# A change to a kernel

A Trainium2 kernel in raw Bass. Each change is traced through the code before it is run; then its result is given, and at the end why.

## The inputs

From the reference program:

~~~python
D_MODEL = 1024
BATCH = 1
SEQ = 1024
DEPTH = 2
D_MIX = D_MODEL
A_WIDTH = D_MIX // 2
A_GROUPS = 8
A_GDIM = A_WIDTH // A_GROUPS
CHUNK = 128
B_HEADS = 8
HEAD_DIM = (D_MIX - A_WIDTH) // B_HEADS
B_WIDTH = B_HEADS * HEAD_DIM
IDX_HEADS = 8
IDX_DIM = HEAD_DIM
TOPK_MAX = 256
Q_BLOCK = 128
ROPE_THETA = 10000.0
LN_EPS = 1e-5
ALPHA = (2.0 * DEPTH) ** 0.25
BETA = (8.0 * DEPTH) ** -0.25
SPLITS = (A_WIDTH, A_WIDTH, A_WIDTH, B_WIDTH, HEAD_DIM, HEAD_DIM, B_WIDTH,
          IDX_HEADS * IDX_DIM, IDX_DIM, IDX_HEADS)
D_IN = sum(SPLITS)
SPLIT_POINTS = tuple(int(p) for p in np.cumsum(SPLITS)[:-1])
DEPTH_2 = 1
GRID_W = 64
PLE_DIM = 256
ATT_HEADS = 8
ATT_KV_HEADS = 2
HEAD_DIM_2 = 128
DN_HEADS = 8
DN_DK = 128
DN_DV = 128
CONV_K = 5
CHUNK_2 = 64
EPS = 1e-6
ATT_W = ATT_HEADS * HEAD_DIM_2
KV_W = ATT_KV_HEADS * HEAD_DIM_2
DN_KW = DN_HEADS * DN_DK
DN_VW = DN_HEADS * DN_DV
_drawn_inputs = setup_inputs
def setup_inputs(seed=0):
    out = dict(first_inputs(seed))
    for name, value in second_inputs(seed + 1).items():
        if name != "x":
            out[name + "_2"] = value
    return out
def setup_inputs(seed=0):
    import zlib
    import numpy as np
    out = dict(_drawn_inputs(seed))
    spreads = {}
    factors = {'v_norm_g': 8.0,
     'v_norm_b': 8.0,
     'b_spatial': 8.0,
     'norm_pre_2': 2.885,
     'q_norm_2': 8.0,
     'k_norm_2': 8.0,
     'dn_norm_2': 21.26,
     'norm_post_2': 13.985,
     'ple_norm_2': 18.176}
    for name, (base, spread) in spreads.items():
        noise = np.random.default_rng([zlib.crc32(name.encode()), seed]).standard_normal(out[name].shape)
        drawn = base * np.exp(spread * noise) if base else spread * noise
        out[name] = __import__('jax').numpy.asarray(drawn.astype(out[name].dtype))
    for name, factor in factors.items():
        out[name] = (out[name] * factor).astype(out[name].dtype)
    return out
~~~

## The kernel

This version passes the check below. Parts that the changes do not touch are left out, as marked.

~~~python
from contextlib import ExitStack
import numpy as np
import concourse.bass as bass
from concourse import mybir
F32 = mybir.dt.float32
F32R = mybir.dt.float32r
I32 = mybir.dt.int32
U32 = mybir.dt.uint32
ALU = mybir.AluOpType
ACT = mybir.ActivationFunctionType
AX = mybir.AxisListType.X
P = 128
SEQ = 1024
D = 1024
NT = SEQ // P
KC = D // P
HALF = 512
# ... lines 18 to 21 left out
HEADS = 8
HD = 64
# ... lines 24 to 32 left out
SC_OFF = [0]
# ... lines 34 to 37 left out
QH, KVH = 8, 2
# ... lines 39 to 76 left out
class Core:
    def __init__(self, nc, t, keep):
        self.nc, self.t, self.keep, self.n = nc, t, keep, 0
        self.sems = []
        self.out_stored = [nc.alloc_semaphore(f"out_stored{i}") for i in range(3)]
        self.ps = keep.enter_context(nc.psum_tensor("psum", [P, 8, HALF], F32))
    def sem(self, name):
        self.n += 1
        self.sems.append(self.nc.alloc_semaphore(f"{name}_{self.n}"))
        return self.sems[-1]
    def recycle_semaphores(self):
        self.nc.all_engine_barrier()
        self.nc.clear_and_free_semaphores(self.sems)
        self.nc.all_engine_barrier()
        self.sems = []
    def sb(self, ctx, name, shape, dt=F32, side="left"):
        self.n += 1
        return ctx.enter_context(self.nc.sbuf_tensor(name, shape, dt, side=side))
class Layer:
    def __init__(self, k, ctx):
        l = k.layer
        self.qs = k.sb(ctx, f"qs_{l}", [P, HEADS, SEQ], F32R)
        self.ks = k.sb(ctx, f"ks_{l}", [P, 2, SEQ], F32R)
        self.val = k.sb(ctx, f"val_{l}", [P, NT, 2, HD])
        self.widx = k.sb(ctx, f"widx_{l}", [P, NT, HEADS])
        self.score = k.sb(ctx, f"score_{l}", [P, SC_OFF[-1]])
# ... lines 103 to 119 left out
class Conditioning:
    def __init__(self, k, jobs, wa, homes):
        self.k, self.jobs, self.bufs, self.acc, self.wa = k, jobs, len(wa), homes, wa
        self.pieces = KC * len(jobs)
        self.s_w = [k.sem(f"w_ada{i}") for i in range(len(wa))]
        self.s_zero, self.s_bias, self.s_acc, self.s_col, self.s_kept = (k.sem(n) for n in (
            "acc_zero", "bias_loaded", "accumulated", "mod_columns", "mod_kept"))
# ... lines 127 to 136 left out
        j, kc = divmod(r, KC)
# ... lines 138 to 144 left out
        j, kc = divmod(r, KC)
# ... lines 146 to 163 left out
class FirstTile:
    def __init__(self, k, ctx, l):
        self.k, self.l = k, l
        self.w_qi = k.sb(ctx, f"w_qi_{l}", [P, KC, HALF], side="right")
        self.w_sm = k.sb(ctx, f"w_sm_{l}", [P, KC, SMALL], side="right")
        self.x = k.sb(ctx, f"x_first_{l}", [P, D], side="right")
        self.hf = k.sb(ctx, f"hf_first_{l}", [P, KC, P], side="right")
        self.st = k.sb(ctx, f"st_first_{l}", [P, 2, 6], side="right")
        self.mv = k.sb(ctx, f"mv_first_{l}", [P, 2], side="right")
        self.rs = k.sb(ctx, f"rstd_first_{l}", [P, 1], side="right")
        self.power = k.sb(ctx, f"power_first_{l}", [P, 1], side="right")
        (self.s_x, self.s_w, self.s_st, self.s_mv, self.s_pow, self.s_rstd, self.s_xn, self.s_xT, self.s_hf) = (
            k.sem(n) for n in ("first_loaded", "first_w_loaded", "first_stats", "first_mean_var", "first_pow", "first_rstd",
                               "first_xn", "first_xT", "first_hT"))
    def load_x(self, sp, x_in):
        sp.dma_start(self.x[:, :], x_in[0:P, :]).then_inc(self.s_x, 16)
    def load_w(self, sp):
        w = self.k.t["w_in"][self.l].rearrange("(k p) n -> p k n", p=P)
        sp.dma_start(self.w_qi[:, :, :], w[:, :, QI0:KI0]).then_inc(self.s_w, 16)
        sp.dma_start(self.w_sm[:, :, 0:2 * HD], w[:, :, K0:ZB0]).then_inc(self.s_w, 16)
        sp.dma_start(self.w_sm[:, :, 2 * HD:], w[:, :, KI0:D_IN]).then_inc(self.s_w, 16)
# ... lines 185 to 190 left out
    def rstd(self, pool):
        pool.memset(self.power[:, :], -0.5).then_inc(self.s_pow, 1)
        pool.wait_ge(self.s_mv, 1)
        pool.tensor_scalar(self.rs[:, :], self.mv[:, 1:2], LN_EPS, None, ALU.add).then_inc(self.s_pow, 1)
        pool.wait_ge(self.s_pow, 2)
        pool.tensor_tensor(self.rs[:, :], self.rs[:, :], self.power[:, :], ALU.pow).then_inc(self.s_rstd, 1)
# ... lines 197 to 207 left out
        for kc in range(KC):
# ... lines 209 to 211 left out
class InputsAhead:
    def __init__(self, k, ctx):
        self.k = k
        self.w0 = k.sb(ctx, "fw0", [P, 2, KC, HALF], F32R, side="right")
        self.hs0 = k.sb(ctx, "fhs0", [P, 2, KC, P], F32R, side="right")
        self.x1 = k.sb(ctx, "fx1", [P, D], side="right")
        self.npre = k.sb(ctx, "npre", [P, KC], side="right")
        self.ss = k.sb(ctx, "fss_ahead", [P, 2], side="right")
        self.rs = k.sb(ctx, "frs_ahead", [P, 2], side="right")
        self.power = k.sb(ctx, "fpow_ahead", [P, 1], side="right")
        (self.s_np, self.s_sx, self.s_pow, self.s_rx, self.s_xn, self.s_xT, self.s_hf, self.s_hi, self.s_lo, self.s_st,
         self.s_whi, self.s_wlo) = (k.sem(n) for n in (
             "pre_norm_loaded", "ahead_squares", "ahead_pow", "ahead_rstd", "ahead_xn", "ahead_xT", "ahead_h_float",
             "ahead_h_hi", "ahead_h_lo", "ahead_h_stored", "ahead_w_hi", "ahead_w_lo"))
        self.s_x = [k.sem(f"ahead_x_loaded{i}") for i in range(2)]
        self.s_w = [k.sem(f"ahead_w_loaded{i}") for i in range(4)]
# ... lines 228 to 234 left out
    def load_x(self, sp, n):
        sp.dma_start(self.x[n][:, :], self.k.t["x2"][n * P:(n + 1) * P, :]).then_inc(self.s_x[n], 16)
    def load_w(self, sp, v):
        if v >= 4:
            sp.wait_ge(self.s_wlo, v - 3)
        sp.dma_start(self.raw[v % 4], self.k.t["w_in_2"][0, v * P:(v + 1) * P, AK0:AK0 + HALF]).then_inc(self.s_w[v % 4], 16)
# ... lines 241 to 247 left out
    def square(self, act, n):
        act.wait_ge(self.s_x[n], 16)
        if n:
            act.wait_ge(self.s_sx, n)
        act.activation(self.hf[:, :], self.x[n][:, :], ACT.Square, accum_out=self.ss[:, n:n + 1]).then_inc(self.s_sx, 1)
    def rstd(self, pool, n):
        if n == 0:
            pool.memset(self.power[:, :], -0.5).then_inc(self.s_pow, 1)
        pool.wait_ge(self.s_sx, n + 1)
        pool.tensor_scalar(self.rs[:, n:n + 1], self.ss[:, n:n + 1], 1.0 / D, EPS, ALU.mult, ALU.add).then_inc(self.s_pow, 1)
        pool.wait_ge(self.s_pow, n + 2)
        pool.tensor_tensor(self.rs[:, n:n + 1], self.rs[:, n:n + 1], self.power[:, :], ALU.pow).then_inc(self.s_rx, 1)
# ... lines 260 to 269 left out
        for kc in range(KC):
# ... lines 271 to 282 left out
def stage_conditioning(k, first):
    nc, t, ps = k.nc, k.t, k.ps
    with ExitStack() as ctx:
# ... lines 286 to 292 left out
        turns = k.sb(ctx, "turns", [P, 2, NT, HD // 2])
# ... lines 294 to 298 left out
        block = ctx.enter_context(nc.Block())
# ... lines 300 to 365 left out
def stage_index_inputs(k, l, x_in, h, first):
    nc, t, ps = k.nc, k.t, k.ps
    XB = 2
    with ExitStack() as ctx:
        xb = [first.x[:, :], h.score[:, 0:D]]
# ... lines 371 to 376 left out
        rstd = k.sb(ctx, f"rstd_{l}", [P, NT])
# ... lines 378 to 386 left out
        s_x = [k.sem(f"x_loaded{i}") for i in range(XB)]
# ... lines 388 to 390 left out
        s_hf, s_hi, s_lo = k.sem("hT_float"), k.sem("hT_hi"), k.sem("hT_lo")
# ... lines 392 to 398 left out
        block = ctx.enter_context(nc.Block())
# ... lines 400 to 571 left out
def stage_select(k, l, h, block):
# ... lines 573 to 584 left out
    with ExitStack() as ctx:
        ring = h.qs[:, :, :].rearrange("p r (x n) -> p r x n", x=2)
        RING, STAGING, LEAD, TMP = HEADS, 3, 2, 4
        PRE_RING, PRE, PRE_TILES, LAG = 4, KC, NT // 2, 5
        SLICES = len(CHUNKS) * KC
        pre = k.sb(ctx, f"prering_{l}", [P, PRE_RING, 2, HALF], F32R)
        stg = [k.sb(ctx, f"stg{i}_{l}", [P, HALF]) for i in range(STAGING)]
# ... lines 592 to 609 left out
        s_st = [k.sem(f"stored{i}") for i in range(TMP)]
        s_hi, s_lo, s_used, s_mm, s_ev, s_pre = (k.sem(n) for n in (
# ... lines 612 to 754 left out
        def _(pool):
# ... lines 756 to 770 left out
            def step(bits, i, found):
                r = i if bits is HI_BITS else len(HI_BITS) + i
                last = i == len(bits) - 1
                following = bits[i + 1:i + 3] + [0.0, 0.0]
# ... lines 775 to 883 left out
            dve.wait_ge(s_found, 1)
            dve.tensor_scalar(cand[:, OWN:NB].bitcast(I32), whigh[:, :], -1.0, 32768.0, ALU.mult, ALU.add)
            link(dve.tensor_scalar(kept[:, OWN:NB].bitcast(I32), wlow[:, :], -1.0, 0.5, ALU.mult, ALU.add))
            link(dve.tensor_tensor(cur[:, OWN:NB], cand[:, OWN:NB], kept[:, OWN:NB], ALU.bitwise_or))
            finish(range(OWN, NB))
        done = Store()
        done.s_mm, done.early, done.all = s_mm, PRE_TILES, NT * len(CHUNKS)
# ... lines 891 to 897 stand in the diff
    TILE = (1, 2, 3, 4, 5, 6, 7, 0)
    VT = NT // 2
    scale = float(HD ** -0.5)
    VALUE_SLOTS = 3
    ROWS = GH // 2 * P
    with ExitStack() as ctx:
        zb = [k.sb(ctx, f"zb{i}_{l}", [P, 4, P]) for i in range(2)]
        yb = [k.sb(ctx, f"yb{i}_{l}", [P, 4, P]) for i in range(2)]
        ya = [k.sb(ctx, f"ya{i}_{l}", [P, 4, P]) for i in range(VT)]
        free_bias = k.sb(ctx, f"free_bias_{l}", [P, FREE_BLOCKS * P])
        pm = [k.sb(ctx, f"pm{i}_{l}", [P, SEQ]) for i in range(PM)]
        pT = [k.sb(ctx, f"pT{i}_{l}", [P, NT, 2, GH // 2, P]) for i in range(2)]
        mx = k.sb(ctx, f"mx_{l}", [P, N])
        nm = k.sb(ctx, f"nm_{l}", [P, N])
        rs = k.sb(ctx, f"rs_{l}", [P, N])
        ri = k.sb(ctx, f"ri_{l}", [P, N])
        gq = [k.sb(ctx, f"gq{i}_{l}", [P, HALF]) for i in range(2)]
        sq = [k.sb(ctx, f"gsq{i}_{l}", [P, HEADS, 2, HD]) for i in range(2)]
        cosq = k.sb(ctx, f"gcos_{l}", [P, HEADS, 2, HD // 2])
        sinq = k.sb(ctx, f"gsin_{l}", [P, HEADS, 2, HD // 2])
# ... lines 918 to 927 stand in the diff
        power = k.sb(ctx, f"gpow_{l}", [P, VT])
        s_qk, s_msk, s_nm, s_exp, s_ri, s_T, s_pT, s_pv, s_km, s_zs, s_y, s_ch = (k.sem(n) for n in (
            "scores", "masked", "neg_max", "exps", "inverse_sums", "turned", "turned_kept", "values", "mix_kept",
            "z_times_values", "y_b", "dve_chain"))
        s_in, s_hi, s_lo, s_mv, s_rstd, s_vc, s_vg, s_vn, s_uz, s_wm, s_mix, s_pow = (k.sem(n) for n in (
            "inputs", "q_hi", "q_lo", "mean_var", "rstd", "v_centred", "v_scaled", "v_normed", "u_times_z", "w_masked",
            "mixed", "power"))
# ... lines 935 to 938 left out
        s_bst = [k.sem(f"y_b_stored{i}") for i in range(2)]
        s_ast = [k.sem(f"y_a_stored{i}") for i in range(2)]
# ... lines 941 to 952 left out
        turn_at, extra_at = [6], []
# ... lines 954 to 956 left out
        def q_turn(m):
            return 4 * m if m < 2 else extra_at[HEADS * (m - 2) + 6]
# ... lines 959 to 962 left out
        def _(sp):
            def load_q(m):
                if m >= 2:
                    sp.wait_ge(s_lo, m - 1)
                sp.dma_start(gq[m % 2][:, :], t["pj"][0, :, TILE[m], :]).then_inc(s_q[m % 2], 16)
            def load_zb(i):
                if i >= 2:
                    sp.wait_ge(s_y, 2 * (i - 1))
                cols = slice(TILE[i] * P, (TILE[i] + 1) * P)
                sp.dma_start(zb[i % 2][:, :, :], t["pj_zbT"][:, :, cols]).then_inc(s_zb[i % 2], 16)
# ... lines 973 to 984 left out
            def store_b(i):
                sp.wait_ge(s_y, 2 * (i + 1))
                cols = slice(TILE[i] * P, (TILE[i] + 1) * P)
                sp.dma_start(t["yTd"][:, 4:8, cols], yb[i % 2][:, :, :]).then_inc(s_bst[i % 2], 16)
            def store_a(m):
                sp.wait_ge(s_pT, y_turn(m) + 1)
                sp.dma_start(t["yTd"][:, 0:4, m * P:(m + 1) * P], ya[m % VT][:, :, :]).then_inc(s_ast[m % 2], 16)
            sp.wait_ge(done.s_mm, done.early)
            for i in range(done.TMP):
                sp.wait_ge(done.s_st[i], 16 * (NT // done.TMP))
            load_q(0)
            load_q(1)
            sp.wait_ge(done.s_lo, done.slices)
            sp.dma_start(ws[:, :, :], t["w_spatial"][l].rearrange("g t s -> t g s")).then_inc(s_ws, 16)
            load_q(2)
            sp.wait_ge(done.s_mm, done.all)
            for i in range(done.TMP):
                sp.wait_ge(done.s_st[i], 16 * (done.all // done.TMP))
# ... lines 1003 to 1012 left out
            for i in range(NT):
# ... lines 1014 to 1021 left out
                if i in (2, 5):
                    b = i // 3
                    load_za(VT * b + 2)
                    load_za(VT * b + 3)
                if i in (4, 7):
                    b = i // 3 - 1
                    for j in range(VT):
                        store_a(VT * b + j)
                if i == 4:
# ... lines 1031 to 1040 stand in the diff
            def scores(n):
                p, hd = divmod(n, HEADS)
                i = TILE[p]
                if hd == 0:
                    pe.wait_ge(s_pT, q_turn(p) + 2)
                if n >= 2:
                    pe.wait_ge(s_msk, n - 1)
# ... lines 1048 to 1052 left out
                mm.then_inc(s_qk, 1)
            def turn(u, tiles):
                if u >= 2:
                    pe.wait_ge(s_pT, u - 1)
                for j in range(len(tiles)):
                    mm = pe.transpose(ps[:, 4 + u % 2, j * P:(j + 1) * P], tiles[j], ident)
                mm.then_inc(s_T, 1)
            def turn_probs(n):
                pe.wait_ge(s_exp, n + 1)
                for q, part in enumerate(parts(n // HEADS)):
                    turn(turn_at[n] + q, [pm[n % PM][:, kb * P:(kb + 1) * P] for kb in part])
            def turn_q(m):
                pe.wait_ge(s_lo, m + 1)
# ... lines 1066 to 1072 left out
            def mix(b, j):
                if j == 0:
                    pe.wait_ge(s_wm, 1)
                    pe.wait_ge(s_vn, VT * (b + 1))
# ... lines 1077 to 1083 left out
            def inverse_rows(v):
                pe.wait_ge(s_ri, v + 1)
                if v:
                    pe.wait_ge(s_y, v)
# ... lines 1088 to 1092 left out
            def values(v, slot):
                i = TILE[v // 2]
                if slot == 0:
                    inverse_rows(v)
                    pe.wait_ge(s_pT, turn_at[GH * v + 3] + len(parts(v // 2)))
                for kb in range(slot * (i + 1) // VALUE_SLOTS, (slot + 1) * (i + 1) // VALUE_SLOTS):
                    for b in range(2):
                        mm = pe.matmul(ps[HD * b:HD * (b + 1), 6, 0:ROWS], h.val[:, kb, b, :], pT[v % 2][:, kb, b, :, :],
                                       start=(kb == 0), stop=(kb == i))
                    if kb == i:
                        mm.then_inc(s_pv, 1)
            pe.wait_ge(done.s_ev, done.all - NT + 2)
            turn_q(0)
            pe.wait_ge(s_ws, 16)
            for q in range(2):
                turn(2 + q, [ws[:, g, :] for g in range(4 * q, 4 * q + 4)])
            turn_q(1)
            pe.wait_ge(done.s_ev, done.all)
            for n in range(AHEAD):
                scores(n)
# ... lines 1113 to 1121 stand in the diff
                    turn_y(y_after(n))
                if mix_after(n) is not None:
                    mix(*mix_after(n))
            for slot in range(VALUE_SLOTS):
                values(N // GH - 1, slot)
        @block.scalar
        def _(act):
            def exps(n):
                keys = (TILE[n // HEADS] + 1) * P
# ... lines 1131 to 1133 left out
            def turned(u):
                act.wait_ge(s_T, u + 1)
                return ps[:, 4 + u % 2, :].rearrange("p (b q) -> p b q", b=4)
            def keep_probs(n):
                i, hd = divmod(n, HEADS)
                v = n // GH
                if n % GH == 0 and v >= 2:
                    act.wait_ge(s_pv, v - 1)
                for q, part in enumerate(parts(i)):
                    m = len(part)
                    src = turned(turn_at[n] + q)
                    act.activation(pT[v % 2][:, part[0]:part[0] + m, n % 2, n % GH // 2, :], src[:, 0:m],
                                   ACT.Copy).then_inc(s_pT, 1)
            def keep_q(m):
                for q in range(2):
                    src = turned(q_turn(m) + q)
                    act.activation(h.qs[:, 4 * q:4 * q + 4, TILE[m] * P:(TILE[m] + 1) * P], src, ACT.Copy).then_inc(s_pT, 1)
            def keep_y(m):
                src = turned(y_turn(m))
                if m >= VT:
                    act.wait_ge(s_ast[m % 2], 16 * ((m - VT) // 2 + 1))
                act.activation(ya[m % VT][:, :, :], src, ACT.Copy).then_inc(s_pT, 1)
            keep_q(0)
            for q in range(2):
                src = turned(2 + q)
                act.activation(wmT[:, 4 * q:4 * q + 4, :], src, ACT.Copy).then_inc(s_pT, 1)
# ... lines 1160 to 1201 left out
        def _(dve):
# ... lines 1203 to 1263 left out
            def centre(b, j):
                dve.wait_ge(s_rstd, b + 1)
                dve.tensor_scalar(gv[:, j, :], gv[:, j, :], mv[:, b, j, 0:1], rstd[:, b, j:j + 1],
                                  ALU.subtract, ALU.mult).then_inc(s_vc, 1)
            def times_z(b, j):
# ... lines 1269 to 1271 left out
                dve.tensor_tensor(uz[:, j, :], uz[:, j, :], za[m % 2][:, :], ALU.mult).then_inc(s_uz, 1)
# ... lines 1273 to 1276 left out
            dve.wait_ge(done.s_mm, done.all)
# ... lines 1278 to 1283 left out
            for n in range(N):
# ... lines 1285 to 1287 left out
                if n % GH == GH - 1:
                    invert(n // GH)
                if n >= 2 * GH and n % GH == 0:
                    gate(n // GH - 2)
# ... lines 1292 to 1295 left out
                if i + 2 < NT and hd == 1:
                    rope_sum(i + 2)
                if i in (1, 4) and hd >= 4:
                    v_stats(i // 3, hd - 4)
                if i in (2, 5) and hd < 4:
                    centre(i // 3, hd)
                if i in (2, 5) and hd >= 4:
# ... lines 1303 to 1360 stand in the diff
                if ahead and n == NT:
# ... lines 1362 to 1382 stand in the diff
            for i in range(3):
                sp.wait_ge(s_st[i], 16 * len(range(i, NT, 3)))
            if ahead:
                sp.wait_ge(ahead.s_st, 16)
        @block.tensor
        def _(pe):
            def part(n, kc):
                for x, (a, b) in enumerate(((0, 0), (0, 1), (1, 0))):
                    for half in range(2):
                        mm = pe.matmul(ps[:, 2 * (n % SLOTS) + half, :], ys[n % YS][:, a, kc, :],
                                       w[:, b, kc, half * HALF:(half + 1) * HALF],
# ... lines 1394 to 1399 stand in the diff
                    if kc == 0:
                        pe.wait_ge(s_ylo, n + 1)
                    part(n, kc)
            for n in range(LEAD, NT):
                pe.wait_ge(s_ylo, n + 1)
                if n >= SLOTS:
                    pe.wait_ge(s_g, n - SLOTS + 1)
                for kc in range(KC):
                    part(n, kc)
            if first:
                pe.wait_ge(s_g, NT - SLOTS + 1)
                first.turn(pe)
            if ahead:
                pe.wait_ge(s_g, NT - SLOTS + 1)
                ahead.turn(pe)
# ... lines 1415 to 1424 stand in the diff
                act.wait_ge(s_wl[kc % STAGING], 16 * (kc // STAGING + 1))
                act.activation(w[:, 0, kc, :], stg[kc % STAGING][:, :], ACT.Copy).then_inc(s_whi, 1)
# ... lines 1427 to 1438 stand in the diff
                ahead.scale(act)
        @block.gpsimd
        def _(pool):
# ... lines 1442 to 1449 stand in the diff
                if n + LEAD < NT:
                    y_lo(n + LEAD)
                pool.wait_ge(s_mv, n + 1)
# ... lines 1453 to 1465 stand in the diff
            for kc in range(KC):
                dve.wait_ge(s_whi, kc + 1)
# ... lines 1468 to 1476 stand in the diff
                if n < NT:
                    z = zb[n % 3]
                    if n >= 3:
                        dve.wait_ge(s_st[n % 3], 16 * (n // 3))
                    dve.wait_ge(s_mm, n + 1)
                    dve.tensor_tensor(z[:, :], ps[:, 2 * (n % 4):2 * (n % 4) + 2, :].rearrange("p a b -> p (a b)"),
                                      k.gate[:, l, :], ALU.mult).then_inc(s_g, 1)
                    dve.wait_ge(s_g, n + 1)
                    dve.wait_ge(s_x[n % 2], 16 * (n // 2 + 1))
                    link(dve.scalar_tensor_tensor(z[:, :], xb[n % 2][:, :], float(ALPHA), z[:, :], ALU.mult, ALU.add))
# ... lines 1487 to 1500 left out
def stage_attention_inputs(k, a, ahead):
# ... lines 1502 to 1508 left out
    SLICES, STAGING = CH * KC, 4
    with ExitStack() as ctx:
# ... lines 1511 to 1515 left out
        xb = [k.sb(ctx, "fx0", [P, D]), ahead.x1]
# ... lines 1517 to 1534 left out
        s_x = [k.sem(f"x_loaded{i}") for i in range(2)]
        s_w = [k.sem(f"w_loaded{i}") for i in range(STAGING)]
        s_st = [k.sem(f"h_stored{i}") for i in range(2)]
        block = ctx.enter_context(nc.Block())
# ... lines 1539 to 1545 left out
        def _(sp):
            win = t["w_in_2"][0].rearrange("(k p) n -> p k n", p=P)
            def load_x(n):
                if n >= 3:
                    sp.wait_ge(s_xT, n - 2)
                sp.dma_start(xb[n % 2][:, :], t["x2"][n * P:(n + 1) * P, :]).then_inc(s_x[n % 2], 16)
            def load_w(v):
                c, kc = divmod(v, KC)
                i = v - KC
                if i >= STAGING:
                    sp.wait_ge(s_wlo, i - STAGING + 1)
                sp.dma_start(late[i % STAGING], win[:, kc, COLS[c]:COLS[c] + HALF].rearrange("p (h q) -> p h q", q=P)
                             ).then_inc(s_w[i % STAGING], 16)
# ... lines 1559 to 1581 left out
        def _(pool):
            pool.memset(power[:, :], -0.5).then_inc(s_pow, 1)
            pool.wait_ge(s_pow, 1)
            done = [1]
# ... lines 1586 to 1776 left out
def stage_dense_attention(k, a, branch):
    nc, t, ps = k.nc, k.t, k.ps
    N = NT * QH
# ... lines 1780 to 1782 left out
    with ExitStack() as ctx:
# ... lines 1784 to 1793 left out
        s_qk, s_nm, s_exp, s_ri, s_row, s_rk, s_T, s_pT, s_lo, s_pv, s_o, s_ch = (k.sem(n) for n in (
# ... lines 1795 to 1800 left out
        block = ctx.enter_context(nc.Block())
# ... lines 1802 to 1810 left out
        def _(pe):
            def scores(n):
# ... lines 1813 to 1844 left out
            def values(m, piece):
# ... lines 1846 to 1975 left out
class BranchAhead:
    def __init__(self, k, mem_at):
        row = 4 * SEQ
        at = k.nc.alloc_sbuf_tensor_at
        self.h = [at("ahead_bh_hi", [P, SEQ], F32R, offset=mem_at), at("ahead_bh_lo", [P, SEQ], F32R, offset=mem_at + KC * row)]
        self.h_in = at("ahead_bh_in", [P, SEQ], F32, offset=mem_at + 4 * row)
        self.w_in = at("ahead_bw_in", [P, HALF], F32, offset=mem_at + 5 * row)
        self.w = at("ahead_bw", [P, 2, HALF], F32R, offset=mem_at + (KC - 1) * row)
class MixAhead:
    TILES = 3
    def __init__(self, k, ctx):
        self.ms = [k.sb(ctx, f"mms{i}", [P, 2, KC, P], F32R, side="right") for i in range(self.TILES)]
        self.w0 = k.sb(ctx, "mw0", [P, 2, D], F32R, side="right")
        self.s_mhi, self.s_mlo = k.sem("mix_hi_ahead"), k.sem("mix_lo_ahead")
def stage_branch(k, yT, w_branch, gate_off, silu_off, mix_out, y_in=None, mix_in=None, ahead=None, conv=None, first=None):
# ... lines 1991 to 1994 left out
    RING, STAGING, LEAD, TMP, U = 4, 3, 2, 3, 8
    SLICES = len(kinds) * KC
    DONE = 1 if first else 0
    with ExitStack() as ctx:
# ... lines 1999 to 2001 left out
        stg = [k.sb(ctx, f"bstg{tag}{i}", [P, HALF]) for i in range(STAGING)]
# ... lines 2003 to 2006 left out
        s_y = [k.sem(f"y_loaded{i}") for i in range(2)]
        s_hi, s_lo, s_hhi, s_hlo, s_yhi, s_ylo = (k.sem(n) for n in ("w_hi", "w_lo", "hT_hi", "hT_lo", "y_hi", "y_lo"))
        s_used, s_mm, s_act, s_sm, s_in, s_mul, s_add, s_st = (k.sem(n) for n in (
            "slice_used", "projected", "activated", "silu_used", "mix_loaded", "multiplied", "mixed", "stored"))
        s_chi, s_clo = k.sem("conv_hi_ahead"), k.sem("conv_lo_ahead")
        block = ctx.enter_context(nc.Block())
# ... lines 2013 to 2193 left out
class ConvAhead:
    ROWS, LB = 4 * 3 * HG * D2, 4 * 2 * 16 * HG * 16
    def __init__(self, k, mem_at):
        self.h = k.nc.alloc_sbuf_tensor_at("ahead_h", [P, 2, SEQ], F32R, offset=mem_at + self.ROWS)
        self.w = k.nc.alloc_sbuf_tensor_at("ahead_w", [P, 2, 2, KC * D2], F32R, offset=mem_at + self.ROWS + self.LB)
class Scan:
    def __init__(self, k, ctx, hg):
        def pair(name, *shape):
            return [k.sb(ctx, f"{name}{r}_{hg}", [P, *shape], side="right") for r in range(2)]
        if hg == 0:
            self.jws = k.nc.alloc_sbuf_tensor_at("jws", [P, 2, KC, HG * P // (2 * KC)], F32R,
                                                 offset=k.nc.sbuf_top - 4 * HG * P)
# ... lines 2206 to 2268 left out
def stage_conv(k, hg, hs, d, sc, ahead, block):
# ... lines 2270 to 2277 left out
    with ExitStack() as ctx:
# ... lines 2279 to 2287 left out
        STAGING = 3
# ... lines 2289 to 2329 left out
        def _(sp):
            win = t["w_in_2"][0].rearrange("(k p) n -> p k n", p=P)
            def load_w(c):
                x, h = column(c)
                off = (DQ0, DK0, DV0)[x] + (hg * HG + h) * D2
                if c - BASE >= 2:
                    sp.wait_ge(s_wlo, c - BASE - 1)
                sp.dma_start(wst[c % 2][:, :, :], win[:, :, off:off + D2]).then_inc(s_w[c % 2], 16)
# ... lines 2338 to 2796 left out
        last.column, last.s_mm, last.s_raw, last.s_cv, last.s_T, last.s_vk = C - 1, s_mm, s_raw, s_cv, s_T, s_vk
    return last
def stage_delta(k, hg, d, sc, block, last):
# ... lines 2800 to 2802 left out
    with ExitStack() as ctx:
# ... lines 2804 to 3067 left out
        def _(act):
# ... lines 3069 to 3108 left out
            def square(st):
                i = st - NORMED[0]
                for r in range(2):
                    act.wait_ge(s_o, 2 * st + r + 1)
                    if i:
                        act.wait_ge(s_sum, 2 * (i - 1) + r + 1)
                    act.activation(sq[r][:, :], d.o[:, tile_of(st, r), :, :].rearrange("p h d -> p (h d)"),
                                   ACT.Square).then_inc(s_sq, 1)
# ... lines 3117 to 3274 left out
        def _(dve):
# ... lines 3276 to 3326 left out
            def values(st, r):
# ... lines 3328 to 3433 left out
def stage_mix_out(k, x3, wg, kept):
    nc, t, ps = k.nc, k.t, k.ps
    THREE = ((0, 0), (0, 1), (1, 0))
    LEAD, SLOTS, STAGING, SLICES = kept.TILES, 4, 3, 2 * KC
    FIRST = 2
    with ExitStack() as ctx:
# ... lines 3440 to 3442 left out
        stg = [k.sb(ctx, f"mstg{i}", [P, HALF]) for i in range(STAGING)]
# ... lines 3444 to 3448 left out
        s_np, s_mhi, s_mlo, s_whi, s_wlo, s_mm, s_ss, s_rs, s_y, s_x3, s_pc = (k.sem(n) for n in (
# ... lines 3450 to 3452 left out
        s_x = [k.sem(f"x_loaded{n}") for n in range(NT)]
        s_w = [k.sem(f"w_loaded{i}") for i in range(STAGING)]
        block = ctx.enter_context(nc.Block())
# ... lines 3456 to 3460 left out
        def _(sp):
# ... lines 3462 to 3465 left out
            def load_w(v):
                name = "w_out_2" if v < SLICES else "w_ple_gate_2"
                kc, half = divmod(v % SLICES, 2)
                i = v - FIRST
                if i >= STAGING:
                    sp.wait_ge(s_wlo, i - STAGING + 1)
                sp.dma_start(stg[i % STAGING][:, :], t[name][0].rearrange("(k p) n -> p k n", p=P)
                             [:, kc, half * HALF:(half + 1) * HALF]).then_inc(s_w[i % STAGING], 16)
            def load_x(n):
                sp.dma_start(x3[:, n, :], t["x2"][n * P:(n + 1) * P, :]).then_inc(s_x[n], 16)
# ... lines 3476 to 3519 left out
        def _(act):
# ... lines 3521 to 3528 left out
            def square(n):
                act.wait_ge(s_mm, n + 1)
                if n:
                    act.wait_ge(s_x3, n)
                act.activation(tmp[:, :], ps[:, 2 * (n % SLOTS):2 * (n % SLOTS) + 2, :].rearrange("p a b -> p (a b)"),
                               ACT.Square, accum_out=ss[:, n:n + 1]).then_inc(s_ss, 1)
# ... lines 3535 to 3577 left out
def stage_ple(k, x3, wg):
# ... lines 3579 to 3581 left out
    with ExitStack() as ctx:
# ... lines 3583 to 3593 left out
        s_w, s_pn, s_p, s_whi, s_wlo, s_pT, s_phi, s_plo, s_xT, s_xhi, s_xlo = (k.sem(n) for n in (
# ... lines 3595 to 3597 left out
        s_st = k.out_stored
        block = ctx.enter_context(nc.Block())
# ... lines 3600 to 3692 left out
        def _(dve):
            link = chainer(dve, s_ch)
            def x_lo(n):
                dve.wait_ge(s_xhi, n + 1)
                dve.tensor_tensor(xs[n % 2][:, 1], ps[:, 6:8, :].rearrange("p a (j q) -> p (a j) q", j=4),
                                  xs[n % 2][:, 0].bitcast(F32), ALU.subtract).then_inc(s_xlo, 1)
            x_lo(0)
            for g in range(NT // 2):
                dve.wait_ge(s_phi, g + 1)
                cols = slice(2 * g * P, 2 * (g + 1) * P)
                dve.tensor_tensor(pT[:, 1, :, cols].rearrange("p c (n q) -> p n c q", n=2),
                                  ps[:, g % 2, :].rearrange("p (n c q) -> p n c q", n=2, c=PC),
                                  pT[:, 0, :, cols].bitcast(F32).rearrange("p c (n q) -> p n c q", n=2),
                                  ALU.subtract).then_inc(s_plo, 1)
            x_lo(1)
            dve.wait_ge(s_pn, 16)
            for n in range(NT + 1):
                if n < NT:
                    dve.wait_ge(s_sg, n + 1)
                    dve.wait_ge(s_e, n + 1)
                    if n >= 3:
                        dve.wait_ge(s_st[n % 3], 16 * (n // 3))
# ... lines 3715 to 3726 left out
def build(nc, t):
    keep = ExitStack()
    with keep:
# ... lines 3730 to 3733 left out
        with ExitStack() as first:
            k.modcol = k.sb(first, "modcol", [P, DEPTH, 2 * KC])
            k.gate = k.sb(first, "gate", [P, DEPTH, D])
            k.cond = k.sb(first, "cond", [P, KC])
            k.ropecs = k.sb(first, "ropecs", [P, 2, NT, HD // 2])
            k.rope = k.sb(first, "rope", [P, 2, NT, 2, HD // 2])
            early = ExitStack()
            tile0 = FirstTile(k, early, 0)
            stage_conditioning(k, tile0)
# ... lines 3743 to 3766 stand in the diff
    t = k.t
    with ExitStack() as att:
        a = Store()
        with ExitStack() as qkv:
            branch_ahead = BranchAhead(k, k.nc.sbuf_base)
            a.qT = k.sb(qkv, "q2T", [P, QH, SEQ])
            a.kT = k.sb(qkv, "k2T", [P, KVH, SEQ])
            a.v = k.sb(qkv, "v2", [P, NT, KVH * D2])
            stage_attention_inputs(k, a, inputs)
            early.close()
# ... lines 3777 to 3781 left out
    k.recycle_semaphores()
    mixing = ExitStack()
    with ExitStack() as delta:
# ... lines 3785 to 3791 left out
        with ExitStack() as heads:
# ... lines 3793 to 3797 left out
            for hg in range(DH // HG):
# ... lines 3799 to 3807 left out
                k.recycle_semaphores()
# ... lines 3809 to 3841 left out
~~~

## The check

Each version is built for the chip and then run in the instruction-level simulator with its race detector on. The run must end, and the outputs must be finite and agree with the reference within bounds. A version can fail by a data race, a semaphore race, a deadlock, NaN or inf, wrong values, a read of memory that it has not written, or a refusal by the build. The simulator fills memory that was never written with NaN and refuses most reads of bytes that still belong to an earlier tile.

## Change 1, to the kernel above

~~~diff
--- before.py
+++ after.py
@@ -891,7 +891,7 @@
         done.s_lo, done.slices = s_lo, PRE + SLICES
         done.s_ev, done.s_st, done.TMP = s_ev, s_st, TMP
     return done
-def stage_attend(k, l, h, block, done):
+def stage_attend(k, l, h, block, done, following):
     nc, t, ps = k.nc, k.t, k.ps
     N = NT * HEADS
     PM, AHEAD, GH = 5, 4, 4
@@ -918,10 +918,10 @@
         za = [k.sb(ctx, f"gza{i}_{l}", [P, HALF]) for i in range(2)]
         ws = k.sb(ctx, f"ws_{l}", [P, GROUPS, P])
         gv = k.sb(ctx, f"gv_{l}", [P, VT, HALF])
-        uz = k.sb(ctx, f"guz_{l}", [P, VT, HALF])
         wmT = k.sb(ctx, f"wmT_{l}", [P, GROUPS, P])
         bs = k.sb(ctx, f"bs_{l}", [P, GROUPS])
         vg = k.sb(ctx, f"vg_{l}", [P, 2, A_W])
+        uz = k.sb(ctx, f"guz_{l}", [P, VT, HALF])
         st = k.sb(ctx, f"gst_{l}", [P, VT, 6])
         mv = k.sb(ctx, f"gmv_{l}", [P, 2, VT, 2])
         rstd = k.sb(ctx, f"grstd_{l}", [P, 2, VT])
@@ -1031,10 +1031,17 @@
                     load_u(1)
                     load_za(VT)
                     load_za(VT + 1)
+                if i == 6:
+                    sp.wait_ge(s_lo, NT)
+                    sp.wait_ge(s_T, q_turn(NT - 1) + 2)
+                    following.load_w(sp, range(following.EARLY_W))
+                    sp.wait_ge(s_uz, NT)
+                    for p in range(following.LEAD):
+                        m = following.ORDER[p]
+                        sp.wait_ge(s_ast[m % 2], 16 * (m // 2 + 1))
+                        sp.wait_ge(s_bst[TILE.index(m) % 2], 16 * (TILE.index(m) // 2 + 1))
+                        following.load_y(sp, p)
             store_b(NT - 1)
-            for i in range(2):
-                sp.wait_ge(s_bst[i], 16 * (NT // 2))
-                sp.wait_ge(s_ast[i], 16 * (NT // 2))
         @block.tensor
         def _(pe):
             ident = k.cst[:, C_ID:C_ID + P]
@@ -1113,9 +1120,9 @@
             for n in range(N):
                 if n + AHEAD < N:
                     scores(n + AHEAD)
+                turn_probs(n)
                 if values_after(n) is not None:
                     values(*values_after(n))
-                turn_probs(n)
                 if q_after(n) is not None:
                     turn_q(q_after(n))
                 if y_after(n) is not None:
@@ -1303,58 +1310,92 @@
                     times_z(i // 3, hd - 4)
             for v in range(N // GH - 2, N // GH):
                 gate(v)
-def stage_first_output(k, l, x_in, x_out, first, ahead):
+        following.s_bst, following.s_ast, following.stores = s_bst, s_ast, NT // 2
+        following.s_qk, following.scores, following.s_msk = s_qk, N, s_msk
+        following.s_pv, following.values = s_pv, N // GH
+        following.s_y, following.s_pT, following.turns = s_y, s_pT, turn_at[N]
+class OutputAhead:
+    LEAD, EARLY_W, STAGING = 3, 3, 4
+    ORDER = (1, 2, 3, 0, 4, 5, 6, 7)
+    STG_AT = 4 * (HEADS * SEQ + 2 * SEQ + NT * 2 * HD + NT * HEADS + SC_OFF[-1]) + 4 * (17408 + 512)
+    def __init__(self, k, l, base):
+        self.k, self.l, self.base = k, l, base
+        self.stg = [k.nc.alloc_sbuf_tensor_at(f"ostg{i}_{l}", [P, D], F32, offset=base + self.STG_AT + 4 * D * i)
+                    for i in range(self.EARLY_W)]
+        self.SMALL_AT = self.STG_AT + 4 * D * self.EARLY_W
+        self.yf = [k.nc.alloc_sbuf_tensor_at(f"oyf_early{i}_{l}", [P, KC, P], F32,
+                                             offset=base + self.SMALL_AT + 256 + 4 * D * i) for i in range(self.LEAD)]
+        self.s_wl = [k.sem(f"w_loaded{i}") for i in range(self.STAGING)]
+        self.s_yl = [k.sem(f"early_y_loaded{i}") for i in range(self.LEAD)]
+    def load_w(self, sp, slices):
+        for kc in slices:
+            sp.dma_start(self.stg[kc % self.STAGING][:, :], self.k.t["w_out"][self.l, kc * P:(kc + 1) * P, :]).then_inc(
+                self.s_wl[kc % self.STAGING], 16)
+    def load_y(self, sp, p):
+        m = self.ORDER[p]
+        sp.dma_start(self.yf[p][:, :, :], self.k.t["yTd"][:, :, m * P:(m + 1) * P]).then_inc(self.s_yl[p], 16)
+def stage_first_output(k, l, x_in, x_out, first, ahead, block, begun):
     nc, t, ps = k.nc, k.t, k.ps
     with ExitStack() as ctx:
         w = k.sb(ctx, f"w_out_{l}", [P, 2, KC, D], F32R)
-        STAGING = 4
-        stg = [k.sb(ctx, f"ostg{i}_{l}", [P, D]) for i in range(STAGING)]
-        LEAD, SLOTS = 3, 4
-        YF = YS = 3 if ahead else 4
+        STAGING, LEAD, SLOTS, ORDER = begun.STAGING, begun.LEAD, 4, begun.ORDER
+        YF, YS = 2, 3 if ahead else 4
+        gb = k.sb(ctx, f"ogb_{l}", [P, 2, D])
+        xb = [k.sb(ctx, f"oxb0_{l}", [P, D])]
         yf = [k.sb(ctx, f"oyf{i}_{l}", [P, KC, P]) for i in range(YF)]
-        ys = [k.sb(ctx, f"oys{i}_{l}", [P, 2, KC, P], F32R) for i in range(YS)]
+        ys = [k.sb(ctx, f"oys{i}_{l}", [P, 2, KC, P], F32R) for i in range(3)]
+        zb = [k.sb(ctx, f"ozb{i}_{l}", [P, D]) for i in range(3)]
+        xb.append(k.sb(ctx, f"oxb1_{l}", [P, D]))
+        begun.stg.append(k.sb(ctx, f"ostg3_{l}", [P, D]))
+        stg = begun.stg
+        k.sb(ctx, f"opad_{l}", [P, (begun.base + begun.STG_AT - nc.sbuf_base) // 4])
+        k.sb(ctx, f"oheld_{l}", [P, begun.EARLY_W * D])
+        s_wl = begun.s_wl
         if ahead:
             ahead.lend(stg)
-        s_wl = [k.sem(f"w_loaded{i}") for i in range(STAGING)]
         s_yl = [k.sem(f"y_loaded{i}") for i in range(YF)]
         s_whi, s_wlo, s_yhi, s_ylo = (k.sem(n) for n in ("w_hi", "w_lo", "y_hi", "y_lo"))
-        xb = [k.sb(ctx, f"oxb{i}_{l}", [P, D]) for i in range(2)]
-        zb = [k.sb(ctx, f"ozb{i}_{l}", [P, D]) for i in range(3)]
-        gb = k.sb(ctx, f"ogb_{l}", [P, 2, D])
         st = k.sb(ctx, f"ost_{l}", [P, 2, 6])
         mv = k.sb(ctx, f"omv_{l}", [P, NT, 2])
         rstd = k.sb(ctx, f"orstd_{l}", [P, NT])
         power = k.sb(ctx, f"opow_{l}", [P, 1])
+        assert nc.sbuf_base <= begun.base + begun.SMALL_AT + 256
+        if YS > 3:
+            k.sb(ctx, f"oheld_small_{l}", [P, (begun.base + begun.SMALL_AT + 256 - nc.sbuf_base) // 4])
+            ys.append(k.sb(ctx, f"oys3_{l}", [P, 2, KC, P], F32R))
         s_gb, s_mm, s_g, s_mv, s_rstd, s_pow, s_o, s_ch = (k.sem(n) for n in (
             "gb_loaded", "projected", "gated", "mean_var", "rstd", "pool_chain", "done",
             "dve_chain"))
         s_x = [k.sem(f"x_loaded{i}") for i in range(2)]
         s_st = [k.sem(f"x_stored{i}") for i in range(3)]
-        block = ctx.enter_context(nc.Block())
         @block.sync
         def _(sp):
             def load_y(n):
-                if n >= YF:
+                if n >= LEAD + YF:
                     sp.wait_ge(s_ylo, n - YF + 1)
-                sp.dma_start(yf[n % YF][:, :, :], t["yTd"][:, :, n * P:(n + 1) * P]).then_inc(s_yl[n % YF], 16)
-            for kc in range(KC):
-                if kc < LEAD:
-                    load_y(kc)
+                m = ORDER[n]
+                sp.dma_start(yf[n % YF][:, :, :], t["yTd"][:, :, m * P:(m + 1) * P]).then_inc(s_yl[n % YF], 16)
+            sp.wait_ge(begun.s_pv, begun.values)
+            for kc in range(begun.EARLY_W, KC):
                 if kc >= STAGING:
                     sp.wait_ge(s_wlo, kc - STAGING + 1)
-                sp.dma_start(stg[kc % STAGING][:, :], t["w_out"][l, kc * P:(kc + 1) * P, :]).then_inc(
-                    s_wl[kc % STAGING], 16)
-            for n in range(LEAD, LEAD + 1):
-                load_y(n)
+                begun.load_w(sp, (kc,))
+                if kc == STAGING:
+                    for i in range(2):
+                        sp.wait_ge(begun.s_bst[i], 16 * begun.stores)
+                        sp.wait_ge(begun.s_ast[i], 16 * begun.stores)
+                    load_y(LEAD)
+                    load_y(LEAD + 1)
             sp.dma_start(gb[:, 0, :], t["ln_g"][l:l + 1, :].to_broadcast([P, D])).then_inc(s_gb, 16)
             sp.dma_start(gb[:, 1, :], t["ln_b"][l:l + 1, :].to_broadcast([P, D])).then_inc(s_gb, 16)
             def load_x(n):
-                sp.dma_start(xb[n % 2][:, :], x_in[n * P:(n + 1) * P, :]).then_inc(s_x[n % 2], 16)
+                m = ORDER[n]
+                sp.dma_start(xb[n % 2][:, :], x_in[m * P:(m + 1) * P, :]).then_inc(s_x[n % 2], 16)
             load_x(0)
             for n in range(NT + 1):
                 if n:
                     sp.wait_ge(s_mv, n)
-                if 0 < n < NT - LEAD:
+                if 1 < n < NT - LEAD:
                     load_y(n + LEAD)
                 if n + 1 < NT:
                     load_x(n + 1)
@@ -1362,21 +1403,23 @@
                     ahead.store_h(sp)
                 if n:
                     sp.wait_ge(s_o, n)
-                    sp.dma_start(x_out[(n - 1) * P:n * P, :], zb[(n - 1) % 3][:, :]).then_inc(s_st[(n - 1) % 3], 16)
+                    m = ORDER[n - 1]
+                    sp.dma_start(x_out[m * P:(m + 1) * P, :], zb[(n - 1) % 3][:, :]).then_inc(s_st[(n - 1) % 3], 16)
                 if first and n == 3:
-                    sp.wait_ge(s_st[0], 16)
+                    first.load_w(sp)
+                if first and n == 5:
+                    sp.wait_ge(s_st[0], 32)
                     first.load_x(sp, x_out)
-                    first.load_w(sp)
                 if ahead and n == 3:
                     sp.wait_ge(s_st[0], 16)
                     sp.wait_ge(s_wlo, KC)
-                    ahead.load_x(sp, 0)
+                    ahead.load_x(sp, 1)
                     ahead.load_npre(sp)
                     for v in range(4):
                         ahead.load_w(sp, v)
-                if ahead and n == 4:
-                    sp.wait_ge(s_st[1], 16)
-                    ahead.load_x(sp, 1)
+                if ahead and n == 5:
+                    sp.wait_ge(s_st[0], 32)
+                    ahead.load_x(sp, 0)
                 if ahead and n in (5, 6):
                     ahead.load_w(sp, 2 * n - 6)
                     ahead.load_w(sp, 2 * n - 5)
@@ -1394,6 +1437,9 @@
                                        start=(kc == 0 and x == 0), stop=(kc == KC - 1 and x == 2))
                 if kc == KC - 1:
                     mm.then_inc(s_mm, 1)
+            pe.wait_ge(begun.s_msk, begun.scores)
+            pe.wait_ge(begun.s_pT, begun.turns)
+            pe.wait_ge(begun.s_y, begun.values)
             for kc in range(KC):
                 pe.wait_ge(s_wlo, kc + 1)
                 for n in range(LEAD):
@@ -1415,10 +1461,18 @@
         @block.scalar
         def _(act):
             def y_hi(n):
-                act.wait_ge(s_yl[n % YF], 16 * (n // YF + 1))
+                if n < LEAD:
+                    act.wait_ge(begun.s_yl[n], 16)
+                else:
+                    act.wait_ge(s_yl[n % YF], 16 * (len(range(LEAD + (n - LEAD) % YF, n + 1, YF))))
+                if n == 1:
+                    act.wait_ge(begun.s_pv, begun.values)
+                if n == LEAD:
+                    act.wait_ge(s_ylo, LEAD)
                 if n >= YS:
                     act.wait_ge(s_mm, n - YS + 1)
-                act.activation(ys[n % YS][:, 0], yf[n % YF][:, :, :], ACT.Copy).then_inc(s_yhi, 1)
+                act.activation(ys[n % YS][:, 0], (begun.yf[n] if n < LEAD else yf[n % YF])[:, :, :], ACT.Copy).then_inc(s_yhi, 1)
+            act.wait_ge(begun.s_qk, begun.scores)
             for kc in range(KC):
                 if kc < LEAD:
                     y_hi(kc)
@@ -1427,12 +1481,12 @@
             for n in range(LEAD, NT):
                 y_hi(n)
                 if ahead and n == NT - 2:
-                    ahead.square(act, 0)
                     for v in range(4):
                         ahead.w_hi(act, v)
             if first:
                 first.modulate(act)
             if ahead:
+                ahead.square(act, 0)
                 ahead.square(act, 1)
                 for v in range(4, KC):
                     ahead.w_hi(act, v)
@@ -1442,8 +1496,8 @@
             pool.memset(power[:, :], -0.5).then_inc(s_pow, 1)
             def y_lo(n):
                 pool.wait_ge(s_yhi, n + 1)
-                pool.tensor_tensor(ys[n % YS][:, 1], yf[n % YF][:, :, :], ys[n % YS][:, 0].bitcast(F32),
-                                   ALU.subtract).then_inc(s_ylo, 1)
+                pool.tensor_tensor(ys[n % YS][:, 1], (begun.yf[n] if n < LEAD else yf[n % YF])[:, :, :],
+                                   ys[n % YS][:, 0].bitcast(F32), ALU.subtract).then_inc(s_ylo, 1)
             for n in range(LEAD):
                 y_lo(n)
             for n in range(NT):
@@ -1453,13 +1507,13 @@
                 pool.tensor_scalar(rstd[:, n:n + 1], mv[:, n, 1:2], LN_EPS, None, ALU.add).then_inc(s_pow, 1)
                 pool.wait_ge(s_pow, n + 2)
                 pool.tensor_tensor(rstd[:, n:n + 1], rstd[:, n:n + 1], power[:, :], ALU.pow).then_inc(s_rstd, 1)
-                if first and n == 5:
+                if first and n == 6:
                     first.rstd(pool)
                 if ahead and 3 <= n < 7:
                     ahead.w_lo(pool, 2 * n - 6)
                     ahead.w_lo(pool, 2 * n - 5)
-                if ahead and 4 <= n < 6:
-                    ahead.rstd(pool, n - 4)
+                if ahead and 5 <= n < 7:
+                    ahead.rstd(pool, n - 5)
         @block.vector
         def _(dve):
             link = chainer(dve, s_ch)
@@ -1468,9 +1522,9 @@
                 dve.tensor_tensor(w[:, 1, kc, :], stg[kc % STAGING][:, :], w[:, 0, kc, :].bitcast(F32),
                                   ALU.subtract).then_inc(s_wlo, 1)
             for n in range(NT + 1):
-                if first and n == 6:
+                if first and n == 7:
                     first.stats(dve)
-                if first and n == 7:
+                if first and n == 8:
                     first.normalise(dve)
                 if ahead and 6 <= n < NT:
                     ahead.normalise(dve, n - 6)
@@ -3743,24 +3797,27 @@
             for l in range(DEPTH):
                 x_in = t["x"][0] if l == 0 else t["x1"]
                 k.layer = l
+                joined = ExitStack()
+                begun = None
                 with ExitStack() as layer:
+                    base = k.nc.sbuf_base
                     h = Layer(k, layer)
-                    joined = ExitStack()
                     with ExitStack() as projecting:
                         h.hT = k.sb(projecting, f"hT_{l}", [P, 2, KC, SEQ], F32R)
                         h.kis = k.sb(projecting, f"kis_{l}", [P, 2, SEQ], F32R)
                         stage_index_inputs(k, l, x_in, h, tile0)
                         early.close()
+                        k.recycle_semaphores()
+                        begun = OutputAhead(k, l, base)
                         block = joined.enter_context(k.nc.Block())
                         done = stage_select(k, l, h, block)
-                    stage_attend(k, l, h, block, done)
-                    joined.close()
-                k.recycle_semaphores()
+                    stage_attend(k, l, h, block, done, begun)
                 if l + 1 < DEPTH:
                     tile0, inputs = FirstTile(k, early, l + 1), None
                 else:
                     tile0, inputs = None, InputsAhead(k, early)
-                stage_first_output(k, l, x_in, t["x1"] if l == 0 else t["x2"], tile0, inputs)
+                stage_first_output(k, l, x_in, t["x1"] if l == 0 else t["x2"], tile0, inputs, block, begun)
+                joined.close()
             k.recycle_semaphores()
         second_block(k, inputs, early)
 def second_block(k, inputs, early):
~~~

### Trace

1. The diff in order.
- `stage_attend` gains `following`.
- `uz` is allocated after `vg`.
- At sync `i == 6`, early loads of `w_out` and `yTd` are added. The closing `s_bst`/`s_ast` waits go.
- On PE, `turn_probs(n)` moves before `values`.
- `following` records semaphores and totals.
- `OutputAhead` is new: three `stg` and three `yf` at fixed offsets, `s_wl`, early `s_yl`.
- `stage_first_output` joins the same block, with a new SBUF order, `YF = 2`, and tiles permuted by `ORDER`.
- Entry waits are added on sync, PE and ACT. The `first`/`ahead` trip numbers shift.
- `build` moves `recycle_semaphores` to after `stage_index_inputs` and closes `joined` after the output stage.

2. Where do the early buffers lie? From the start of attend, in floats: `zb` 1024, `yb` 1024, `ya` 2048, `pm` 5120, `pT` 8192, together 17408, the constant in `STG_AT`. Then `mx`..`ri` take 256 and `free_bias` `FREE_BLOCKS*128`. The constant 512 fits `FREE_BLOCKS` = 2, whose value is left out. `gq` (1024) plus `sq` (2048) is exactly `EARLY_W*D` = 3072, so `stg[0..2]` lie over `gq` and `sq`. The waits `s_lo >= NT` and `s_T >= q_turn(NT-1)+2` cover the q splits and the last q transposes. Closed on that layout.

3. Early `yf` starts 64 floats past `sq`: `yf[0]` 64..1088 (`cosq`, `sinq`, start of `za`), `yf[1]` 1088..2112 (`za`, start of `ws`), `yf[2]` 2112..3136 (`ws`, and `gv[:,0,0:64]`). `s_lo` covers the rope tables, `s_uz >= NT` covers `za`, and `s_T` covers the much earlier `ws` transposes. Does `mix(1,0)` still read `gv`? Its place (`mix_after`) and the sync waits heading trip 6 are left out. Printed: `v_n` is complete around head 43 to 47, and store_a of batch 1 is at `i == 7`. This order stays unproven; nothing printed shows a failure.

4. Is the DRAM `yTd` ready for tiles 1, 2, 3? `s_ast[1] >= 16`, `s_ast[0] >= 32`, `s_ast[1] >= 32`; stores 0 to 3 were issued at `i == 4`. `TILE.index` gives 0, 1, 2, so `s_bst` thresholds are 16, 16, 32. Tiles 1 and 3 may be in flight together on one semaphore, and the Trainium skill's DMA page warns that such a partial count can mix two transfers. The existing `keep_y(5)` waits for `s_ast[1] >= 16` over the very same two stores and is accepted by the detector. For tile 1, a mixed count may be a risk on the chip, while the check accepted that wait in this kernel. Tile 3 waits for the full 32.

5. Can sync block itself at `i == 6`? `s_uz` 8 needs dve head 47, whose `load_za(6)`, `load_za(7)` are at `i == 5` and `load_u(1)` at `i == 4`. Batch 0 stores are out. No printed wait needs a later sync instruction.

6. PE swap. At n = 4v `turn_probs` issues turn u, or turns u and u+1, needing `s_pT >= u-1` and, for the second, `u`, both kept from earlier turns. ACT's `keep_probs(4v)` needs `s_pv >= v-1`, that is values(v-2). The tail runs values(15) after the loop, so values lag one group and values(v-2) are already issued. Turn numbering is unchanged because q and y turns still follow. No cycle.

7. Output-stage memory against live attend memory. Let L be the Layer size in floats; `SC_OFF[-1]` is left out, and with all 36 blocks L = 15936.
- `w` high 0..8191 is exactly `qs`; ACT waits for `s_qk >= N`, so all scores have been computed.
- `w` low 8192..16383 covers `ks`, `val`, `widx`, `score` and part of `zb`. DVE writes it after its own last gate, which needs the last values.
- `gb`, `xb[0]`, `yf` cover `zb`, `yb`, `ya`, `free_bias`, `pm`; their DMAs follow `s_pv` and the full `s_bst`/`s_ast` waits at `kc == STAGING`.
- `ys[0]` is 5568..7616 in attend offsets, inside `pm` (4352..9472); ACT has kept every probability turn, so PE has read `pm`.
- `ys[1]` reaches 9664, inside `pT`; ACT waits for `s_pv` at `n == 1`.
- `stg[3]`, `xb[1]` in `pT`: loaded after `s_pv`.
- `opad` is 33856-32768 = 1088 floats, positive. A smaller score buffer of 33 blocks gives 704, with the same ownership.

8. Small tiles: `ost` 48, `omv` 64, `orstd` 32, `opow` 4 bytes; padded to 32 each that is 192, below the 256 of the assert. `ys[3]` (layer 0) lies on early `yf` buffers; `if n == LEAD: act.wait_ge(s_ylo, LEAD)` closes it. Pool's `memset(power)` falls on the first bytes of `cosq`, last used by the q rope long before. Pool's own attend stream is left out.

9. `yf` ring: n=3 slot 1, n=4 slot 0, n=5 slot 1, n=7 slot 1. Expected counts 16*len(range): n=3 gives 16, n=5 gives 32, n=7 gives 48, n=6 on slot 0 gives 32. Load 5 waits for `s_ylo >= 4`, so tile index 3 has been consumed. Trips n=2,3,4 load 5,6,7; 3 and 4 were loaded earlier. Complete.

10. PSUM entry: PE waits for `s_msk >= N`, `s_pT >= turn_at[N]`, `s_y >= 16`. Score, turn and value banks are drained, and mix results were read before the y turns counted in `s_pT`. Closed.

11. Permuted stores: x2 tile 1 is index 0, `s_st[0]` 16; tile 0 is index 3, `s_st[0]` 32. `ahead.load_x(1)` at n=3 waits for 16, `load_x(0)` and `first.load_x` at n=5 wait for 32, and index 3 is issued at n=4. Right.

12. Deadlock in the shifted work? Pool n=3 `w_lo(0)` needs ACT past `y_hi(6)`: `s_mm >= 4` and load 6 at sync n=3, available. Pool n=5 `w_lo(4)` needs squares 0 and 1; x0 is loaded at sync n=5 before `load_w(4)`, after `s_o >= 5`, which dve reaches in trip 5. dve n=6 `normalise(0)` needs pool n=5, which needs `s_mv >= 6`, done. dve n=7 likewise uses pool n=6 and sync n=6. For `first`: stats at dve 7, rstd at pool 6 after `s_mv` 7, normalise at trip 8, the loop's last trip. No cycle.

13. Right-side tiles may overlap the tail of attend or early `yf[2]`. The first writes there are at sync n=3, after `s_mv >= 3`; that implies `s_ylo >= 3` and every engine past attend. Closed. With all 36 blocks the left total of layer 1 grows by about 364 bytes (36901 floats to 36992); its base is not printed, so the limit cannot be formed.

14. Semaphores: `begun`'s are allocated after the moved recycle; layer 1's `FirstTile` ones survive until `stage_index_inputs` has used them. Whether that stage leaves a store uncounted at its end is left out. The moved clear changes which groups are live together, but the printed groups stay below the 256 on the core, of which some are reserved.

15. Forecast: no printed line fails. The riskiest new access is early `yf[2]` over `gv[:,0,0:64]`, supported only by `s_uz` and the left-out waits at trip 6; the other overlaps close mostly on waits named above. A race there is the likeliest failure, then the space sum. A pass is more likely.

Verdict before the run: it passes the check (chance of passing: 72 in 100).

### Result

The version passed the check.

## Why change 1 passed

A near version deadlocked:

~~~text
DeadlockException: Deadlock detected!
simulate(): machine quiescent with 21 timeline(s) still parked — deadlock:
  core 0 I-13658: parked on SemWait { wait: SyncWait { sync_type: semaphore, id: 202, ant_name: Some("done_520"), wait_mode: sem_ge_imm, wait_value: Some(5), wait_reg: None }, receive_overhead_ns: 0 }
  core 0 I-14045: parked on SemWait { wait: SyncWait { sync_type: semaphore, id: 195, ant_name: Some("y_lo_509"), wait_mode: sem_ge_imm, wait_value: Some(8), wait_reg: None }, receive_overhead_ns: 12 }
[cut]
~~~

From that version to this one:

~~~diff
--- before.py
+++ after.py
@@ -1484,8 +1484,8 @@
                     for v in range(4):
                         ahead.w_hi(act, v)
-                    ahead.square(act, 0)
             if first:
                 first.modulate(act)
             if ahead:
+                ahead.square(act, 0)
                 ahead.square(act, 1)
                 for v in range(4, KC):
~~~

The riskiest place was the position of `ahead.square(act, 0)` in ACT's program order. That square waits for `s_x[0]`. Sync now issues `ahead.load_x(sp, 0)` at `n == 5`, because x2 tile 0 is order index 3. Sync reaches that load only after `sp.wait_ge(s_o, n)` with n = 5.

The near version put the square after `y_hi(6)` and before `y_hi(7)`. Pool issues `y_lo(7)` in trip 4, ahead of the `rstd` work for index 4, and `y_lo(7)` waits for `y_hi(7)`. DVE therefore lacks the `rstd` it needs to finish index 4, `s_o` stays below 5, the x2 load is never issued, and ACT never leaves the square.

The message agrees: I-13658 is parked on `done_520` for 5, which is sync's wait. I-14045 is parked on `y_lo_509` for 8, likely PE's `pe.wait_ge(s_ylo, n + 1)` at n = 7. The part of the DVE tail that raises `s_o` is left out; its dependence on `s_rstd` is inferred.

In the passing version the square stands in the later `if ahead:` block, after all `y_hi`. `y_lo(7)` then completes, `s_o` reaches 5 and the load arrives. The rule comes from the code: an in-order engine must not wait for something that needs its own later instruction. The run shows it in the simulator only; the chip was not run.

The trace in hindsight. The forecast was right. Step 12 came closest: it tied x0 to "after s_o >= 5, which dve reaches in trip 5". It did not name the deciding link, Pool's trip 4 `y_lo(7)` needing `y_hi(7)` ahead of the square.

Step 13 is false in "36901 floats to 36992" and "about 364 bytes". That sets an unpadded old end against a bound. With step 8's padding both ways and all 36 blocks the ends are 36912 and 36976 floats, 256 bytes apart; with 33 blocks the new end is 36592 floats, below the old one.

Steps 3 and 6 rested on the left-out `mix_after`, `values_after` and `parts`; step 2 guessed `FREE_BLOCKS`. The pass settles for the simulator the `gv` overlap, the space and the semaphore count. Step 4's shared `s_ast[1]` threshold stays open for the chip (not run).

To carry over. When a reordered output delays a reload, place each wait for that reload on an in-order engine after every instruction of that engine that the reload itself depends on, tracing through Pool's and DVE's order as well.
